# A change to a kernel

A Trainium2 kernel in Tile. Each change is traced through the code before it is run; then its result is given, and at the end why.

## The inputs

From the reference program:

~~~python
D_MODEL = 1024
BATCH = 1
SEQ = 256
DEPTH = 1
F32 = jnp.float32
MEM_LEN = 256
DIFF_HEADS = 8
DIFF_HEAD_DIM = 64
DIFF_V_DIM = 2 * DIFF_HEAD_DIM
ROPE_THETA = 500000.0
ROT_DIM = DIFF_HEAD_DIM // 4
Q_BLOCK = 128
GDN_HEADS = 8
GDN_HEAD_DIM = 128
CONV_WIDTH = 4
CHUNK = 64
MEM_HEADS = 4
MEM_HEAD_DIM = D_MODEL // MEM_HEADS
N_EXPERTS = 32
TOP_K = 4
EXPERT_FF = D_MODEL
SWIGLU_LIMIT = 7.0
SWIGLU_ALPHA = 1.702
EXPERT_BLOCK = 128
DEEPNORM_ALPHA = (2 * DEPTH) ** 0.25
DEEPNORM_BETA = (8 * DEPTH) ** -0.25
DIFF_QK_W = DIFF_HEADS * 2 * DIFF_HEAD_DIM
DIFF_V_W = DIFF_HEADS * DIFF_V_DIM
GDN_W = GDN_HEADS * GDN_HEAD_DIM
IN_SPLITS = (DIFF_QK_W, DIFF_QK_W, DIFF_V_W, GDN_W, GDN_W, GDN_W, GDN_W,
             GDN_HEADS, GDN_HEADS, D_MODEL, D_MODEL)
IN_PROJ_W = 3 * DIFF_QK_W + 4 * GDN_W + 2 * GDN_HEADS + 2 * D_MODEL
kernel_name = "hybrid_diffattn_gdn_moe_deepnorm"
~~~

The reference program's inputs, by name, type and shape:

~~~text
x: float32 [1, 256, 1024]
mem: float32 [1, 256, 1024]
positions: int32 [1, 256]
w_in: float32 [1, 1024, 9232]
diff_lambda_q1: float32 [1, 64]
diff_lambda_k1: float32 [1, 64]
diff_lambda_q2: float32 [1, 64]
diff_lambda_k2: float32 [1, 64]
diff_subln_g: float32 [1, 128]
w_diff_o: float32 [1, 1024, 1024]
gdn_conv_w: float32 [1, 4, 3072]
gdn_A_log: float32 [1, 8]
gdn_dt_bias: float32 [1, 8]
gdn_norm_g: float32 [1, 128]
w_gdn_o: float32 [1, 1024, 1024]
w_mix_o: float32 [1, 1024, 1024]
ln1_g: float32 [1, 1024]
ln1_b: float32 [1, 1024]
w_cq: float32 [1, 1024, 1024]
w_ck: float32 [1, 1024, 1024]
w_cv: float32 [1, 1024, 1024]
w_co: float32 [1, 1024, 1024]
ln2_g: float32 [1, 1024]
ln2_b: float32 [1, 1024]
w_router: float32 [1, 1024, 32]
b_router: float32 [1, 32]
w_exp_in: float32 [1, 32, 1024, 2048]
b_exp_in: float32 [1, 32, 2048]
w_exp_out: float32 [1, 32, 1024, 1024]
b_exp_out: float32 [1, 32, 1024]
ln3_g: float32 [1, 1024]
ln3_b: float32 [1, 1024]
~~~

## The kernel

This version passes the check below. Parts that the changes do not touch are left out, as marked.

~~~python
import math
from contextlib import ExitStack
import numpy as np
import concourse.bacc as bacc
import concourse.bass as bass
import concourse.tile as tile
from concourse import mybir
from concourse.bass_utils import run_bass_kernel_spmd
from concourse.masks import make_identity
from concourse._compat import with_exitstack
F32 = mybir.dt.float32
F32R = mybir.dt.float32r
BF16 = mybir.dt.bfloat16
I32 = mybir.dt.int32
U32 = mybir.dt.uint32
AF = mybir.ActivationFunctionType
OP = mybir.AluOpType
AX = mybir.AxisListType
P = 128
D = 1024
T = 256
NT = T // P
KT = D // P
E = 32
CAP = 64
HD = 8
NB = (2, 3, 3)
ALPHA = 2.0 ** 0.25
LAMBDA_INIT = 0.8 - 0.6 * math.exp(0.0)
NEG = -1.0e30
ROPE_THETA = 500000.0
ROT = 16
DQ, DK, DV, GQ, GK, GV, GZ, GB, GA, GTA, GTB = (
    0, 1024, 2048, 3072, 4096, 5120, 6144, 7168, 7176, 7184, 8208)
@with_exitstack
def layer_kernel(ctx, tc, a, out, dbg=None):
    nc = tc.nc
    dbg = dbg or {}
    def probe(name, src):
        if name in dbg:
            nc.sync.dma_start(dbg[name], src)
    PSUM = bass.MemoryType.PSUM
    left, right = ExitStack(), ExitStack()
    def pool(stack, name, bufs=1, side="left"):
        return stack.enter_context(tc.tile_pool(name=name, bufs=bufs, side=side, reuse_waits="tile"))
    stP = ExitStack()
    pg = stP.enter_context(tc.tile_pool(name="pg", bufs=NB[0], space=PSUM))
    pj = stP.enter_context(tc.tile_pool(name="pj", bufs=NB[1], space=PSUM))
    pp = stP.enter_context(tc.tile_pool(name="pp", bufs=NB[2], space=PSUM))
    keep = pool(ctx, "keep")
    ring = pool(ctx, "ring", bufs=3)
    def gbank(name):
        return pg.tile([P, 512], F32, tag="pg", name=name)
    def jbank(name):
        return pj.tile([P, 512], F32, tag="pj", name=name)
    def bank(name):
        return pp.tile([P, 512], F32, tag="pp", name=name)
    def v4(ps):
        return ps.rearrange("p (u c) -> p u c", u=4)
    def v2(ps, n=2):
        return ps.rearrange("p (u c) -> p u c", u=2)
    stW = ExitStack()
    wk = pool(stW, "wk", side="right")
    tp = pool(stW, "tp", bufs=2, side="right")
    hl = pool(stW, "hl", bufs=2, side="right")
    stA = ExitStack()
    A0 = pool(stA, "A0")
    w_in = a["w_in"]
    def wchunk(view, name):
        w = ring.tile([P, 8, 512], F32, tag="ring", name=name)
        nc.sync.dma_start(w, view)
        return w
    def sq(name, half):
        return a[name][0].rearrange("(k p) n -> p k n", p=P)[:, :, half * 512:half * 512 + 512]
    def split_load(dst, src, name):
        h, l = dst
        view = src.rearrange("(k p) t -> p k t", p=P)
        for q in range(4):
            raw = tp.tile([P, 2, T], F32, tag="u", name=f"{name}raw{q}")
            ks = slice(2 * q, 2 * q + 2)
            nc.sync.dma_start(raw, view[:, ks, :])
            nc.scalar.activation(h[:, ks, :], raw, AF.Copy)
            nc.vector.tensor_tensor(l[:, ks, :], raw, h[:, ks, :], op=OP.subtract)
    def hl_tile(p, tag, name):
        t = p.tile([P, 2, 8, T], F32R, tag=tag, name=name)
        return t[:, 0], t[:, 1]
    xT = hl_tile(A0, "xT", "xT")
    split_load(xT, a["xT"], "xT")
    w_abr = wk.tile([P, KT, 16], F32, name="w_abr")
    nc.gpsimd.dma_start(w_abr, a["w_ab"])
    convw = wk.tile([P, 24, 4], F32, name="convw")
    nc.gpsimd.dma_start(convw, a["conv_wT"].rearrange("p (b w) -> p b w", w=4))
    alog = wk.tile([P, HD], F32, name="alog")
    nc.gpsimd.dma_start(alog, a["gdn_A_log"].to_broadcast([P, HD]))
    dtb = wk.tile([P, HD], F32, name="dtb")
    nc.gpsimd.dma_start(dtb, a["gdn_dt_bias"].to_broadcast([P, HD]))
    posi = wk.tile([P, NT], I32, name="posi")
    nc.gpsimd.dma_start(posi, a["positions"].rearrange("o (t p) -> p (o t)", p=P))
    lamv = wk.tile([P, 4, 64], F32, name="lamv")
    for i, nm in enumerate(("diff_lambda_q1", "diff_lambda_k1", "diff_lambda_q2", "diff_lambda_k2")):
        nc.gpsimd.dma_start(lamv[:, i, :], a[nm].to_broadcast([P, 64]))
    gng = wk.tile([P, 1], F32, name="gng")
    nc.gpsimd.dma_start(gng, a["gdn_norm_g"].rearrange("o p -> p o"))
    slg = wk.tile([P, 1], F32, name="slg")
    nc.gpsimd.dma_start(slg, a["diff_subln_g"].rearrange("o p -> p o"))
    ident = keep.tile([P, P], F32, name="ident")
    make_identity(nc, ident)
    iota_s = keep.tile([P, T], F32, name="iota_s")
    nc.gpsimd.iota(iota_s, pattern=[[1, T]], base=0, channel_multiplier=0,
                   allow_small_or_imprecise_dtypes=True)
    Gt = keep.tile([P, NT, E], F32, name="Gt")
    posm = keep.tile([P, NT, E], F32, name="posm")
    cnt_i = keep.tile([1, E], I32, name="cnt_i")
    identb = wk.tile([P, P], BF16, name="identb")
    nc.vector.tensor_copy(identb, ident)
    ones = wk.tile([P, P], F32, name="ones")
    nc.vector.memset(ones, 1.0)
    rmc = wk.tile([P, P], F32, name="rmc")
    nc.gpsimd.iota(rmc, pattern=[[1, P]], base=0, channel_multiplier=-1,
                   allow_small_or_imprecise_dtypes=True)
    upper = wk.tile([P, P], F32, name="upper")
    nc.vector.tensor_scalar(upper, rmc, 0.0, None, op0=OP.is_ge)
    iota_e = wk.tile([P, E], F32, name="iota_e")
    nc.gpsimd.iota(iota_e, pattern=[[1, E]], base=0, channel_multiplier=0,
                   allow_small_or_imprecise_dtypes=True)
    def rsqrt(p, v, n, tag, steps=3):
        h = p.tile([P, n], I32, tag=tag + "h", name=tag + "h")
        nc.vector.tensor_scalar(h, v.bitcast(I32), 1, None, op0=OP.arith_shift_right)
        s = p.tile([P, n], I32, tag=tag + "s", name=tag + "s")
        nc.vector.tensor_scalar(s, h, -1.0, float(0x5F3759DF), op0=OP.mult, op1=OP.add)
        y = s.bitcast(F32)
        t = p.tile([P, n], F32, tag=tag + "t", name=tag + "t")
        r = p.tile([P, n], F32, tag=tag + "r", name=tag + "r")
        for _ in range(steps):
# ... lines 135 to 139 left out
    def addmask(name, cond, fill):
        f = tp.tile([P, P], F32, tag="same", name=name + "f")
        nc.vector.tensor_scalar(f, rmc, 0.0, fill, op0=cond, op1=OP.mult)
        b = wk.tile([P, P], BF16, name=name)
        nc.vector.tensor_copy(b, f)
        return b
# ... lines 146 to 148 left out
    pidx = wk.tile([P, 1], I32, name="pidx")
    nc.gpsimd.iota(pidx, pattern=[[0, 1]], base=0, channel_multiplier=1)
    fidx = tp.tile([P, P], I32, tag="u", name="fidx")
    nc.gpsimd.iota(fidx, pattern=[[1, P]], base=0, channel_multiplier=0)
    pf = wk.tile([P, 1], F32, name="pf")
    pi2 = wk.tile([P, 1], I32, name="pi2")
    LV = [1, 2, 4, 8, 16, 32, 64]
    MT = {}
    prev = None
    for s in LV + [128]:
        sh = int(math.log2(s))
        fi2 = tp.tile([P, P], I32, tag="th", name=f"fi2_{s}")
# ... lines 161 to 163 left out
        b = tp.tile([P, P], F32, tag="same", name=f"same{s}")
        nc.vector.tensor_copy(b, fi2)
        nc.vector.tensor_scalar(b, b, pf, None, op0=OP.is_equal)
        if s > 1:
            m = wk.tile([P, P], F32, name=f"MT{s // 2}")
            nc.vector.tensor_tensor(m, b, prev, op=OP.subtract)
            if s == 2:
                M1 = wk.tile([P, P], F32, name="M1")
# ... lines 172 to 177 left out
    lprod = tp.tile([P, 2, 64], F32, tag="th", name="lprod")
    nc.vector.tensor_tensor(lprod[:, 0, :], lamv[:, 0, :], lamv[:, 1, :], op=OP.mult)
    nc.vector.tensor_tensor(lprod[:, 1, :], lamv[:, 2, :], lamv[:, 3, :], op=OP.mult)
    lsum = wk.tile([P, 2], F32, name="lsum")
    nc.vector.tensor_reduce(lsum, lprod, axis=AX.X, op=OP.add)
    nc.scalar.activation(lsum, lsum, AF.Exp)
    nlam = wk.tile([P, 1], F32, name="nlam")
# ... lines 185 to 188 left out
    posf = wk.tile([P, NT], F32, name="posf")
    nc.vector.tensor_copy(posf, posi)
    invf = np.power(np.float32(ROPE_THETA), -np.arange(0, ROT, 2, dtype=np.float32) / np.float32(ROT))
    ang = wk.tile([P, NT, 8], F32, name="ang")
    for i in range(8):
        nc.vector.tensor_scalar(ang[:, :, i], posf, float(invf[i]), None, op0=OP.mult)
    rr = wk.tile([P, NT, 8], F32, name="rr")
    rn = wk.tile([P, NT, 8], F32, name="rn")
    MAGIC = 12582912.0
    TWO_PI = 2.0 * math.pi
# ... lines 199 to 209 left out
    PI_LO = 3.1415925
    nc.vector.tensor_scalar(rr, rr, PI_LO, -PI_LO, op0=OP.min, op1=OP.max)
    nc.vector.tensor_scalar(rn, rn, PI_LO, -PI_LO, op0=OP.min, op1=OP.max)
    sin = wk.tile([P, NT, 8], F32, name="sin")
    cos = wk.tile([P, NT, 8], F32, name="cos")
    nc.scalar.activation(sin, rr, AF.Sin)
    nc.scalar.activation(cos, rn, AF.Sin)
    def split(raw, shape, name):
        h = hl.tile(shape, F32R, tag="wh", name=name + "h")
        l = hl.tile(shape, F32R, tag="wl", name=name + "l")
        nc.scalar.activation(h, raw, AF.Copy)
        nc.vector.tensor_tensor(l, raw, h, op=OP.subtract)
        return h, l
    def proj_fm(ps, src, w, cb, name):
        h, l = split(w[:, :, cb * P:(cb + 1) * P], [P, KT, P], f"{name}{cb}")
        for k in range(KT):
            nc.tensor.matmul(ps, h[:, k, :], src[0][:, k, :], start=k == 0, stop=False)
            nc.tensor.matmul(ps, h[:, k, :], src[1][:, k, :], start=False, stop=False)
            nc.tensor.matmul(ps, l[:, k, :], src[0][:, k, :], start=False, stop=k == KT - 1)
# ... lines 229 to 242 left out
    beta = wk.tile([P, NT, HD], F32, name="beta")
    gdec = wk.tile([P, NT, HD], F32, name="gdec")
    ab = wk.tile([P, NT, 16], F32, name="ab")
    w_ab = wk.tile([P, 2, KT, 16], F32R, tag="w_ab", name="w_ab")
# ... lines 247 to 251 left out
        sl = ps_ab[:, t * 16:t * 16 + 16]
# ... lines 253 to 260 left out
    spx = wk.tile([P, NT, HD], F32, name="spx")
    spa = wk.tile([P, NT, HD], F32, name="spa")
    spu = wk.tile([P, NT, HD], F32, name="spu")
# ... lines 264 to 281 left out
    Gc = wk.tile([P, NT, HD], F32, name="Gc")
    Gn = wk.tile([P, NT, HD], F32, name="Gn")
    eG = wk.tile([P, NT, HD], F32, name="eG")
    eGl = wk.tile([P, NT, HD], F32, name="eGl")
# ... lines 286 to 295 left out
    gp = pool(stA1, "gp", bufs=1)
    def split_evac(dst, hs, ts, ps, scale, name):
        h, l = dst[0][:, hs, ts], dst[1][:, hs, ts]
        nc.scalar.activation(h, ps, AF.Copy, scale=scale)
        nc.vector.scalar_tensor_tensor(l, ps, scale, h, op0=OP.mult, op1=OP.subtract)
    def bmask(m):
        return m[:, None, :].to_broadcast([P, 4, P])
    units = [(hl_, c) for hl_ in range(2) for c in range(2)]
    def gdn_proj(g):
        res = []
        ws = [wchunk(w_in[2 * g], f"w_g{g}0"), wchunk(w_in[2 * g + 1], f"w_g{g}1")]
        for i in range(3):
            dst = gp.tile([P, 2, T], F32, tag="qkv"[i] + "T", bufs=2, name=f"{'qkv'[i]}T{g}")
            u = tp.tile([P, 2, T], F32, tag="u", name=f"u{g}{i}")
# ... lines 310 to 319 left out
            th = tp.tile([P, 2, T], F32, tag="th", name=f"th{g}{i}")
# ... lines 321 to 323 left out
        zs = gp.tile([P, NT, 2 * P], F32, tag="zs", bufs=2, name=f"zs{g}")
# ... lines 325 to 330 left out
    def gdn_chain(g, QT, KTt, VT, zs):
        H = [2 * g, 2 * g + 1]
        Hs = slice(2 * g, 2 * g + 2)
        ps_n = gbank(f"ps_n{g}")
        for i, src in enumerate((QT, KTt)):
            s2 = tp.tile([P, 2, T], F32, tag="th", name=f"s2_{i}{g}")
# ... lines 337 to 342 left out
        ss = gp.tile([P, 2, NT, 2], F32, tag="ss", name=f"ss{g}")
# ... lines 344 to 347 left out
        bk = gp.tile([P, NT, 2], F32, tag="bk", name=f"bk{g}")
        nc.vector.tensor_tensor(bk, beta[:, :, Hs], rk, op=OP.mult)
        bk2 = gp.tile([P, NT, 2], F32, tag="bk2", name=f"bk2{g}")
        nc.vector.tensor_tensor(bk2, bk, rk, op=OP.mult)
        nbkg = gp.tile([P, 2], F32, tag="nbkg", name=f"nbkg{g}")
# ... lines 353 to 359 left out
        qkT = gp.tile([P, 4, P], F32, tag="qkT", name=f"qkT{g}")
# ... lines 361 to 369 left out
        L = gp.tile([P, 4, P], F32, tag="L", name=f"L{g}")
# ... lines 371 to 380 left out
        Tm = gp.tile([P, 4, P], F32, tag="Tm", name=f"Tm{g}")
        R = gp.tile([P, 4, P], F32, tag="R", name=f"R{g}")
        ps = gbank(f"ps_lt{g}")
        for u in range(4):
            nc.tensor.transpose(ps[:, u * P:(u + 1) * P], L[:, u, :], ident)
        W = gp.tile([P, 4, P], F32, tag="W", name=f"W{g}")
        nc.vector.tensor_tensor(W, v4(ps), bmask(MT[1]), op=OP.mult)
        nc.vector.tensor_tensor(R, bmask(ident), W, op=OP.subtract)
        nc.vector.tensor_tensor(Tm, L, bmask(M1), op=OP.mult)
        nc.vector.tensor_tensor(Tm, bmask(ident), Tm, op=OP.subtract)
# ... lines 391 to 393 left out
        kx = gp.tile([P, 4, P], F32, tag="kx", name=f"kx{g}")
# ... lines 395 to 400 left out
        vb = gp.tile([P, 4, P], F32, tag="vb", name=f"vb{g}")
# ... lines 402 to 409 left out
        for s in LV[1:]:
# ... lines 411 to 413 left out
            W = gp.tile([P, 4, P], F32, tag="W", name=f"W{g}_{s}")
# ... lines 415 to 424 left out
        go = gp.tile([P, NT, 2, P], F32, tag="go", name=f"go{g}")
# ... lines 426 to 431 left out
        vw = gp.tile([P, 4, P], F32, tag="vw", name=f"vw{g}")
# ... lines 433 to 439 left out
        S = gp.tile([P, 2, P], F32, tag="S", name=f"S{g}")
# ... lines 441 to 450 left out
        v1 = gp.tile([P, 2, P], F32, tag="v1", name=f"v1{g}")
# ... lines 452 to 460 left out
        gss = gp.tile([P, NT, 2], F32, tag="gss", name=f"gss{g}")
        for c in range(NT):
            for hh in range(2):
                j = tp.tile([P, P], F32, tag="same", name=f"gj{g}{c}{hh}")
                nc.scalar.activation(j, go[:, c, hh, :], AF.Square, accum_out=gss[:, c, hh:hh + 1])
        rq2 = gp.tile([P, NT, 2], F32, tag="rq2", name=f"rq2{g}")
# ... lines 467 to 470 left out
        gsc = gp.tile([P, NT, 2], F32, tag="gsc", name=f"gsc{g}")
# ... lines 472 to 476 left out
        ps = gbank(f"ps_goT{g}")
# ... lines 478 to 481 left out
    def diff_v(g2):
        w = wchunk(w_in[12 + g2], f"w_dv{g2}")
        dv = dp.tile([P, NT, 512], F32, tag="dv", name=f"dv{g2}")
        pss = proj_tm(xT, w, 0, 512, f"dv{g2}")
        for t in range(NT):
            nc.scalar.activation(dv[:, t], pss[t], AF.Copy)
        return dv
    def diff_qk(g):
        w = wchunk(w_in[8 + g], f"w_d{g}")
        dT = dp.tile([P, 4, T], F32, tag="dT", name=f"dT{g}")
        pss = proj_tm(xT, w, 0, 512, f"d{g}")
        for t in range(NT):
            nm = f"d{g}{t}"
            tok = dp.tile([P, 512], F32, tag="tok", name="tok" + nm)
# ... lines 496 to 500 left out
            r4 = dp.tile([P, 4, 8, 8], F32, tag="r4", bufs=1, name="r4" + nm)
# ... lines 502 to 514 left out
    def diff_attn(g, dT, dv):
        do = dp.tile([P, NT, 2, P], F32, tag="do", bufs=1, name=f"do{g}")
        dss = dp.tile([P, NT, 2], F32, tag="dss", bufs=1, name=f"dss{g}")
        for hh in range(2):
            h = 2 * g + hh
            ex = dp.tile([P, 2, 2, T], F32, tag="ex", name=f"ex{h}")
            mx = dp.tile([P, 2, 2], F32, tag="mx", name=f"mx{h}")
            se = dp.tile([P, 2, 2], F32, tag="se", name=f"se{h}")
# ... lines 523 to 539 left out
            for t in range(NT):
# ... lines 541 to 544 left out
                for kb in range(t + 1):
                    nc.tensor.transpose(ps[:, (t + kb) * P:(t + kb + 1) * P], ex[:, t, 0, kb * P:(kb + 1) * P],
                                        ident)
            pT = dp.tile([P, 3, P], F32, tag="pT", name=f"pT{h}")
            nc.vector.tensor_copy(pT, ps[:, 0:384].rearrange("p (u c) -> p u c", u=3))
            po = bank(f"ps_do{h}")
            hs = slice((h % 4) * P, (h % 4 + 1) * P)
            nc.tensor.matmul(po[:, 0:P], pT[:, 0, :], dv[:, 0, hs], start=True, stop=True)
            nc.tensor.matmul(po[:, P:T], pT[:, 1, :], dv[:, 0, hs], start=True, stop=False)
            nc.tensor.matmul(po[:, P:T], pT[:, 2, :], dv[:, 1, hs], start=False, stop=True)
            for t in range(NT):
                j = tp.tile([P, P], F32, tag="same", name=f"dj{h}{t}")
# ... lines 557 to 559 left out
        drs = rsqrt(dp, dss.rearrange("p t h -> p (t h)"), 4, "drs").rearrange("p (t h) -> p t h", t=NT)
        ps = bank(f"ps_doT{g}")
        for hh in range(2):
            for t in range(NT):
                nc.vector.tensor_scalar(do[:, t, hh, :], do[:, t, hh, :], drs[:, t, hh:hh + 1], None, op0=OP.mult)
                nc.tensor.transpose(ps[:, hh * T + t * P:hh * T + (t + 1) * P], do[:, t, hh, :], ident)
        split_evac(doT, slice(2 * g, 2 * g + 2), slice(0, T), v2(ps), slg, f"doT{g}")
    cur = gdn_proj(0)
    dv = None
    for g in range(4):
# ... lines 570 to 574 left out
        if g < 3:
            cur = gdn_proj(g + 1)
    for nm, t in (("goT", goT), ("doT", doT)):
        probe(nm + "h", t[0].bitcast(F32))
        probe(nm + "l", t[1].bitcast(F32))
    stA1.close()
    stM = ExitStack()
    mp_ = pool(stM, "mp_", side="right")
    ga = pool(stA, "ga")
    mT = hl_tile(mp_, "mT", "mT")
    gates = []
    for i in range(2):
        gt = ga.tile([P, 8, T], F32, tag=f"gate{i}", name=f"gate{i}")
        gates.append(gt)
    def fm_pairs(src, view, name, done):
        for half in range(2):
            w = wchunk(view(half), f"w_{name}{half}")
            for pr in range(2):
                ps = jbank(f"ps_{name}{half}{pr}")
                for j in range(2):
                    proj_fm(ps[:, j * T:(j + 1) * T], src, w, pr * 2 + j, f"w{name}{half}")
                j0 = half * 4 + pr * 2
                done(slice(j0, j0 + 2), v2(ps))
    for i in range(2):
        fm_pairs(xT, lambda half: w_in[14 + 2 * i + half], f"gt{i}",
                 lambda js, ps: nc.scalar.activation(gates[i][:, js, :], ps, AF.Tanh, scale=0.5))
    def merge_a(js, ps):
        nc.vector.scalar_tensor_tensor(gates[0][:, js, :], gates[0][:, js, :], 1.0, ps, op0=OP.add, op1=OP.mult)
    def merge_b(js, ps):
        g0, g1 = gates[0][:, js, :], gates[1][:, js, :]
        nc.vector.scalar_tensor_tensor(g1, g1, 1.0, ps, op0=OP.add, op1=OP.mult)
        nc.vector.tensor_tensor(g0, g0, g1, op=OP.add)
        split_evac(mT, js, slice(0, T), g0, 0.5, "mT")
    fm_pairs(doT, lambda half: sq("w_diff_o", half), "diffo", merge_a)
    fm_pairs(goT, lambda half: sq("w_gdn_o", half), "gdno", merge_b)
    stA.close()
    late = pool(ctx, "late")
    ring2 = pool(ctx, "ring2", bufs=2)
    x2 = late.tile([P, NT, D], F32, name="x2")
    acc = late.tile([P, NT, D], F32, name="acc")
    bp = pool(stM, "bp", side="right")
    def load_ln(name, p, tag):
        gb = p.tile([P, 2, D], F32, tag=tag, name=name + "_gb")
        nc.gpsimd.dma_start(gb[:, 0], a[name + "_g"].to_broadcast([P, D]))
        nc.gpsimd.dma_start(gb[:, 1], a[name + "_b"].to_broadcast([P, D]))
        return gb
    def layer_norm(p, r, gb, dst):
        st = p.tile([P, 2, 6], F32, tag="ln_st", name="ln_st")
        for i in range(2):
            nc.vector.bn_stats(st[:, i, :], r[:, i * 512:(i + 1) * 512])
        mv = p.tile([P, 2], F32, tag="ln_mv", name="ln_mv")
        nc.vector.bn_aggr(mv, st.rearrange("p a b -> p (a b)"))
        ve = p.tile([P, 1], F32, tag="ln_ve", name="ln_ve")
        nc.vector.tensor_scalar(ve, mv[:, 1:2], 1e-5, None, op0=OP.add)
        rs = rsqrt(p, ve, 1, "ln")
        nc.vector.tensor_scalar(r, r, mv[:, 0:1], rs, op0=OP.subtract, op1=OP.mult)
        nc.vector.tensor_tensor(r, r, gb[:, 0], op=OP.mult)
        nc.vector.tensor_tensor(dst, r, gb[:, 1], op=OP.add)
    def residual(src, wname, res, ln, dst):
        for half in range(2):
            w = wchunk(sq(wname, half), f"{wname}{half}")
            pss = proj_tm(src, w, 0, 512, f"{wname}{half}")
            hs = slice(half * 512, half * 512 + 512)
            for t in range(NT):
                nc.vector.scalar_tensor_tensor(dst[:, t, hs], res[:, t, hs], ALPHA, pss[t],
                                               op0=OP.mult, op1=OP.add)
        for t in range(NT):
            layer_norm(wk, dst[:, t], ln, dst[:, t])
    xt = bp.tile([P, NT, D], F32, tag="xt", name="xt")
    nc.gpsimd.dma_start(xt, a["x"][0].rearrange("(t p) d -> p t d", p=P))
    x1 = bp.tile([P, NT, D], F32, tag="x1", name="x1")
    residual(mT, "w_mix_o", xt, load_ln("ln1", bp, "ln"), x1)
    probe("x1", x1)
    memT = hl_tile(bp, "memT", "memT")
    split_load(memT, a["memT"], "memT")
    mkT = bp.tile([P, 8, T], F32, tag="mkT", name="mkT")
    fm_pairs(memT, lambda half: sq("w_ck", half), "ck",
             lambda js, ps: nc.scalar.activation(mkT[:, js, :], ps, AF.Copy))
    mv_ = bp.tile([P, NT, D], F32, tag="mv", name="mv_")
    for half in range(2):
        w = wchunk(sq("w_cv", half), f"w_cv{half}")
        pss = proj_tm(memT, w, 0, 512, f"cv{half}")
        for t in range(NT):
            nc.scalar.activation(mv_[:, t, half * 512:half * 512 + 512], pss[t], AF.Copy)
    x1T = hl_tile(mp_, "mT", "x1T")
    for t in range(NT):
        for hq in range(2):
            ps = bank(f"ps_x1T{t}{hq}")
            for u in range(4):
                k = hq * 4 + u
                nc.tensor.transpose(ps[:, u * P:(u + 1) * P], x1[:, t, k * P:(k + 1) * P], ident)
            split_evac(x1T, slice(hq * 4, hq * 4 + 4), slice(t * P, (t + 1) * P), v4(ps), 1.0, "x1T")
    cqT = bp.tile([P, 8, T], F32, tag="xt", name="cqT")
    fm_pairs(x1T, lambda half: sq("w_cq", half), "cq",
             lambda js, ps: nc.scalar.activation(cqT[:, js, :], ps, AF.Copy, scale=1.0 / 16.0))
    coT = hl_tile(bp, "memT", "coT")
    for h in range(4):
        ps = bank(f"ps_cs{h}")
        for t in range(NT):
            for b in range(2):
                nc.tensor.matmul(ps[:, t * T:(t + 1) * T], cqT[:, 2 * h + b, t * P:(t + 1) * P],
                                 mkT[:, 2 * h + b, :], start=b == 0, stop=b == 1)
        mx = wk.tile([P, 2], F32, tag="cmx", name=f"cmx{h}")
        se = wk.tile([P, 2], F32, tag="cse", name=f"cse{h}")
        ex = tp.tile([P, 2, T], F32, tag="u", name=f"cex{h}")
        nc.vector.tensor_reduce(mx, v2(ps), axis=AX.X, op=OP.max, negate=True)
# ... lines 681 to 684 left out
        for t in range(NT):
            nc.vector.tensor_scalar(ex[:, t], ex[:, t], se[:, t:t + 1], None, op0=OP.mult)
        ps = bank(f"ps_cpT{h}")
        for t in range(NT):
            for kb in range(2):
                nc.tensor.transpose(ps[:, (kb * 2 + t) * P:(kb * 2 + t + 1) * P],
                                    ex[:, t, kb * P:(kb + 1) * P], ident)
        pT = tp.tile([P, 2, T], F32, tag="th", name=f"cpT{h}")
        nc.vector.tensor_copy(pT, v2(ps))
        ps = bank(f"ps_co{h}")
        for b in range(2):
            j = 2 * h + b
            for kb in range(2):
                nc.tensor.matmul(ps[:, b * T:(b + 1) * T], mv_[:, kb, j * P:(j + 1) * P], pT[:, kb, :],
                                 start=kb == 0, stop=kb == 1)
        split_evac(coT, slice(2 * h, 2 * h + 2), slice(0, T), v2(ps), 1.0, f"coT{h}")
    residual(coT, "w_co", x1, load_ln("ln2", bp, "ln"), x2)
    probe("x2", x2)
    x2T = bp.tile([P, 8, T], F32, tag="mkT", name="x2T")
    for t in range(NT):
        for hq in range(2):
            ps = bank(f"ps_x2T{t}{hq}")
            for u in range(4):
                k = hq * 4 + u
                nc.tensor.transpose(ps[:, u * P:(u + 1) * P], x2[:, t, k * P:(k + 1) * P], ident)
            nc.scalar.activation(x2T[:, hq * 4:hq * 4 + 4, t * P:(t + 1) * P], v4(ps), AF.Copy)
    wr = wk.tile([P, KT, E], F32, tag="w_ab", name="wr")
    nc.gpsimd.dma_start(wr, a["w_router"][0].rearrange("(k p) e -> p k e", p=P))
    br = bp.tile([P, E], F32, name="br")
    nc.gpsimd.dma_start(br, a["b_router"].to_broadcast([P, E]))
    b2 = bp.tile([E, D], F32, tag="mv", name="b2")
    nc.gpsimd.dma_start(b2, a["b_exp_out"][0])
    Mk = bp.tile([P, NT, E], F32, name="Mk")
    for t in range(NT):
        ps = bank(f"ps_r{t}")
        for k in range(KT):
            nc.tensor.matmul(ps[:, :E], x2T[:, k, t * P:(t + 1) * P], wr[:, k, :], start=k == 0,
                             stop=k == KT - 1)
        lg = bp.tile([P, E], F32, tag="lg", name=f"lg{t}")
        nc.vector.tensor_tensor(lg, ps[:, :E], br, op=OP.add)
        m8 = bp.tile([P, 8], F32, tag="m8", name=f"m8{t}")
        i8 = bp.tile([P, 8], U32, tag="i8", name=f"i8{t}")
        nc.vector.max(m8, lg)
        nc.vector.max_index(i8, m8, lg)
        i8f = bp.tile([P, 8], F32, tag="i8f", name=f"i8f{t}")
        nc.vector.tensor_copy(i8f, i8)
        nm = bp.tile([P, 1], F32, tag="nm", name=f"nm{t}")
        nc.vector.tensor_scalar(nm, m8[:, 0:1], -1.0, None, op0=OP.mult)
        e4 = bp.tile([P, 4], F32, tag="e4", name=f"e4{t}")
        s4 = bp.tile([P, 1], F32, tag="s4", name=f"s4{t}")
        nc.scalar.activation(e4, m8[:, 0:4], AF.Exp, bias=nm, accum_out=s4)
        nc.vector.reciprocal(s4, s4)
        nc.vector.tensor_scalar(e4, e4, s4, None, op0=OP.mult)
        oh = bp.tile([P, E], F32, tag="oh", name=f"oh{t}")
        for j in range(4):
            nc.vector.tensor_scalar(oh, iota_e, i8f[:, j:j + 1], None, op0=OP.is_equal)
            if j == 0:
                nc.vector.tensor_copy(Mk[:, t], oh)
                nc.vector.tensor_scalar(Gt[:, t], oh, e4[:, j:j + 1], None, op0=OP.mult)
            else:
                nc.vector.tensor_tensor(Mk[:, t], Mk[:, t], oh, op=OP.add)
                nc.vector.scalar_tensor_tensor(Gt[:, t], oh, e4[:, j:j + 1], Gt[:, t], op0=OP.mult, op1=OP.add)
    ps = bank("ps_pos")
    nc.tensor.matmul(ps[:, 0:E], upper, Mk[:, 0], start=True, stop=True)
    nc.tensor.matmul(ps[:, E:2 * E], ones, Mk[:, 0], start=True, stop=False)
    nc.tensor.matmul(ps[:, E:2 * E], upper, Mk[:, 1], start=False, stop=True)
    nc.vector.tensor_tensor(posm.rearrange("p t e -> p (t e)"), ps[:, 0:2 * E],
                            Mk.rearrange("p t e -> p (t e)"), op=OP.mult)
    nc.vector.tensor_scalar(posm, posm, -1.0, None, op0=OP.add)
    nc.tensor.matmul(ps[0:1, 128:128 + E], ones[:, 0:1], Mk[:, 0], start=True, stop=False)
    nc.tensor.matmul(ps[0:1, 128:128 + E], ones[:, 0:1], Mk[:, 1], start=False, stop=True)
    nc.vector.tensor_copy(cnt_i, ps[0:1, 128:128 + E])
    probe("Gt", Gt)
    probe("posm", posm)
    gT = bp.tile([E, T], F32, tag="xt", name="gT")
    ps = bank("ps_gT")
    for t in range(NT):
        nc.tensor.transpose(ps[:E, t * P:(t + 1) * P], Gt[:, t], ident)
    nc.vector.tensor_copy(gT, ps[:E, :T])
    for t in range(NT):
        for half in range(2):
            hs = slice(half * 512, half * 512 + 512)
            ps = bank(f"ps_b2{t}{half}")
            nc.tensor.matmul(ps, gT[:, t * P:(t + 1) * P], b2[:, hs], start=True, stop=True)
            nc.vector.scalar_tensor_tensor(acc[:, t, hs], x2[:, t, hs], ALPHA, ps, op0=OP.mult, op1=OP.add)
    stM.close()
    stW.close()
    stP.close()
    pg = ctx.enter_context(tc.tile_pool(name="pg2", bufs=4, space=PSUM))
    pp = ctx.enter_context(tc.tile_pool(name="pp2", bufs=4, space=PSUM))
    stE = ExitStack()
    mp = pool(stE, "mp", side="right")
    md = pool(stE, "md", bufs=2, side="right")
    ring3 = pool(ctx, "ring3", bufs=4)
    b1 = mp.tile([E, 2 * D], F32, name="b1")
    nc.gpsimd.dma_start(b1, a["b_exp_in"][0])
    nslot = [0]
    RINGS = ((ring, "ring"),) * 3 + ((ring2, "ring2"),) * 2 + ((ring3, "ring3"),) * 4
    def echunk(shape, view, name):
        p, tag = RINGS[nslot[0] % len(RINGS)]
        nslot[0] += 1
        w = p.tile(shape, F32, tag=tag, name=name)
        nc.sync.dma_start(w, view)
        return w
    def gather(oh, n, name):
        xg = md.tile([P, KT, n], F32, tag=f"xg{n}", bufs=2 if n > CAP else 1, name=name)
        per = 512 // n
        for k0 in range(0, KT, per):
            ps = bank(name + f"p{k0}")
            for k in range(k0, k0 + per):
                for t in range(NT):
                    nc.tensor.matmul(ps[:, (k - k0) * n:(k - k0 + 1) * n], x2[:, t, k * P:(k + 1) * P],
                                     oh[:, t, :], start=t == 0, stop=t == NT - 1)
            nc.scalar.activation(xg[:, k0:k0 + per, :], ps.rearrange("p (k n) -> p k n", n=n), AF.Copy)
        return xg
    def expert_block(e, w1, w2, xg, ct, nm):
        pgt = gbank("pgt" + nm)
        pup = gbank("pup" + nm)
        sel = ident[0:E, e:e + 1].to_broadcast([E, CAP])
        for i, ps in enumerate((pgt, pup)):
            for j in range(2):
                nc.tensor.matmul(ps[j * CAP:(j + 1) * CAP, :], sel,
                                 b1[:, i * D + j * 512:i * D + j * 512 + 512], start=True, stop=False)
        for k in range(KT):
            w = w1[k // 2][:, k % 2, :]
            for i, ps in enumerate((pgt, pup)):
                for j in range(2):
                    nc.tensor.matmul(ps[j * CAP:(j + 1) * CAP, :], xg[:, k, :],
                                     w[:, i * D + j * 512:i * D + j * 512 + 512],
                                     start=False, stop=k == KT - 1)
        def h_tile(n):
            return md.tile([P, 512], F32, tag="h", bufs=4, name=n + nm)
        hg, hu, th = h_tile("hg"), h_tile("hu"), h_tile("th")
        nc.vector.tensor_scalar(hg, pgt, 7.0, None, op0=OP.min)
        nc.vector.tensor_scalar(hu, pup, 7.0, -7.0, op0=OP.min, op1=OP.max)
        nc.scalar.activation(th, hg, AF.Tanh, scale=0.851)
        nc.vector.scalar_tensor_tensor(hu, hu, 1.0, hg, op0=OP.add, op1=OP.mult)
        nc.vector.scalar_tensor_tensor(hu, th, 1.0, hu, op0=OP.add, op1=OP.mult)
        pt = bank("pt" + nm)
        for u in range(4):
            nc.tensor.transpose(pt[:, u * P:(u + 1) * P], hu[:, u * P:(u + 1) * P], ident)
        at = h_tile("at")
        at = at.rearrange("p (u c) -> p u c", u=4)
        nc.scalar.activation(at, v4(pt), AF.Copy, scale=0.5)
        py = bank("py" + nm)
        for k in range(KT):
            lhs = at[:, k % 4, (k // 4) * CAP:(k // 4 + 1) * CAP]
            for j in range(2):
                nc.tensor.matmul(py[j * CAP:(j + 1) * CAP, :], lhs,
                                 w2[k // 4][:, k % 4, j * 512:(j + 1) * 512],
                                 start=k == 0, stop=k == KT - 1)
        y = h_tile("y")
        nc.scalar.activation(y, py, AF.Copy)
        for t in range(NT):
            for j in range(2):
                pc = bank(f"pc{t}{j}" + nm)
                rows = slice(j * CAP, (j + 1) * CAP)
                nc.tensor.matmul(pc, ct[rows, t * P:(t + 1) * P], y[rows, :], start=True, stop=True)
                hs = slice(j * 512, j * 512 + 512)
                nc.vector.tensor_tensor(acc[:, t, hs], acc[:, t, hs], pc, op=OP.add)
    def onehot(e, n, base, cap, nm):
        oh = md.tile([P, NT, n, cap], F32, tag=f"oh{n}", bufs=1, name="oh" + nm)
        og = md.tile([P, NT, n, 2, cap], F32, tag=f"og{n}", bufs=1, name="og" + nm)
        for t in range(NT):
            nc.vector.tensor_tensor(oh[:, t], posm[:, t, e:e + n, None].to_broadcast([P, n, cap]),
                                    iota_s[:, None, base:base + cap].to_broadcast([P, n, cap]), op=OP.is_equal)
            for j in range(2):
                nc.vector.tensor_tensor(og[:, t, :, j, :], oh[:, t],
                                        Gt[:, t, e:e + n, None].to_broadcast([P, n, cap]), op=OP.mult)
        return oh, og
    def gate_rows(og, i, nm):
        ps = bank("pct" + nm)
        for t in range(NT):
            nc.tensor.transpose(ps[:, t * P:(t + 1) * P], og[:, t, i].rearrange("p a s -> p (a s)"), ident)
        ct = md.tile([P, T], F32, tag="ct", name="ct" + nm)
        nc.vector.tensor_copy(ct, ps[:, :T])
        return ct
    def extra_block(e, w1, w2, b):
        nm = f"x{e}_{b}"
        oh, og = onehot(e, 1, b * CAP, CAP, nm)
        xg = gather(oh[:, :, 0, :], CAP, "xg" + nm)
        expert_block(e, w1, w2, xg, gate_rows(og, 0, nm), nm)
    w1v = a["w_exp_in"][0]
    w2v = a["w_exp_out"][0]
    GRP = 2
    for e in range(E):
        if e % GRP == 0:
            oh, og = onehot(e, GRP, 0, CAP, f"g{e}")
            xg = gather(oh.rearrange("p t n s -> p t (n s)"), GRP * CAP, f"xg{e}")
        w1 = [echunk([P, 2, 2 * D], w1v[e, 2 * P * c:2 * P * (c + 1), :].rearrange("(k p) n -> p k n", p=P),
                     f"w1_{e}_{c}") for c in range(4)]
        w2 = [echunk([P, 4, D], w2v[e, 4 * P * c:4 * P * (c + 1), :].rearrange("(k p) n -> p k n", p=P),
                     f"w2_{e}_{c}") for c in range(2)]
        i = e % GRP
        expert_block(e, w1, w2, xg[:, :, i * CAP:(i + 1) * CAP], gate_rows(og, i, f"{e}"), f"{e}")
        cnt = nc.values_load(cnt_i[0:1, e:e + 1])
        with tc.If(cnt > CAP):
            extra_block(e, w1, w2, 1)
            with tc.If(cnt > 2 * CAP):
                extra_block(e, w1, w2, 2)
                extra_block(e, w1, w2, 3)
    ln3 = load_ln("ln3", ring, "ring")
    for t in range(NT):
        layer_norm(mp, acc[:, t], ln3, acc[:, t])
        nc.sync.dma_start(out[0, t * P:(t + 1) * P, :], acc[:, t])
    stE.close()
_PLAIN = ["x", "positions", "diff_lambda_q1", "diff_lambda_k1", "diff_lambda_q2", "diff_lambda_k2",
          "diff_subln_g", "w_diff_o", "gdn_A_log", "gdn_dt_bias", "gdn_norm_g", "w_gdn_o", "w_mix_o",
          "ln1_g", "ln1_b", "w_cq", "w_ck", "w_cv", "w_co", "ln2_g", "ln2_b", "w_router", "b_router",
          "w_exp_in", "b_exp_in", "w_exp_out", "b_exp_out", "ln3_g", "ln3_b"]
def layout(inputs):
    arr = {n: np.ascontiguousarray(inputs[n]) for n in _PLAIN}
# ... lines 897 to 908 left out
    cols = np.concatenate(cols)
    arr["w_in"] = np.ascontiguousarray(w[:, cols].reshape(KT, P, 18, 512).transpose(2, 1, 0, 3))
    arr["w_ab"] = np.ascontiguousarray(w[:, GB:GB + 16].reshape(KT, P, 16).transpose(1, 0, 2))
    return arr
def build(arr, dbg_shapes=None):
    nc = bacc.Bacc("TRN2", target_bir_lowering=False, num_devices=1)
    a = {n: nc.dram_tensor(f"in_{n}_dram", v.shape, mybir.dt.from_np(v.dtype), kind="ExternalInput").ap()
         for n, v in arr.items()}
    out = nc.dram_tensor("out_0_dram", (1, T, D), F32, kind="ExternalOutput").ap()
    dbg = {n: nc.dram_tensor(f"dbg_{n}", s, F32, kind="ExternalOutput").ap()
           for n, s in (dbg_shapes or {}).items()}
    with tile.TileContext(nc) as tc:
        layer_kernel(tc, a, out, dbg)
    return nc
def kernel(**inputs):
    arr = layout(inputs)
    nc = build(arr)
    r = run_bass_kernel_spmd(nc, [{f"in_{n}_dram": v for n, v in arr.items()}], core_ids=[0])
    return r.results[0]["out_0_dram"]
~~~

## The check

Each version is built for the chip and then run in the instruction-level simulator with its race detector on. The run must end, and the outputs must be finite and agree with the reference within bounds. A version can fail by a data race, a semaphore race, a deadlock, NaN or inf, wrong values, a read of memory that it has not written, or a refusal by the build. The simulator fills memory that was never written with NaN and refuses most reads of bytes that still belong to an earlier tile. Tile gives a tile its slot at its first write; tiles of one tag take their slots in the order in which the code first writes them, while other ready work may be reordered; a deadlock over slots is found when the kernel is built.

## Change 1, to the kernel above

~~~diff
--- before.py
+++ after.py
@@ -25,6 +25,7 @@
 CAP = 64
 HD = 8
 NB = (2, 3, 3)
+NRING = (3, 2, 4)
 ALPHA = 2.0 ** 0.25
 LAMBDA_INIT = 0.8 - 0.6 * math.exp(0.0)
 NEG = -1.0e30
@@ -48,7 +49,7 @@
     pj = stP.enter_context(tc.tile_pool(name="pj", bufs=NB[1], space=PSUM))
     pp = stP.enter_context(tc.tile_pool(name="pp", bufs=NB[2], space=PSUM))
     keep = pool(ctx, "keep")
-    ring = pool(ctx, "ring", bufs=3)
+    ring = pool(ctx, "ring", bufs=NRING[0])
     def gbank(name):
         return pg.tile([P, 512], F32, tag="pg", name=name)
     def jbank(name):
@@ -609,10 +610,23 @@
     fm_pairs(goT, lambda half: sq("w_gdn_o", half), "gdno", merge_b)
     stA.close()
     late = pool(ctx, "late")
-    ring2 = pool(ctx, "ring2", bufs=2)
+    ring2 = pool(ctx, "ring2", bufs=NRING[1])
     x2 = late.tile([P, NT, D], F32, name="x2")
     acc = late.tile([P, NT, D], F32, name="acc")
     bp = pool(stM, "bp", side="right")
+    b1 = late.tile([3 * E, 2 * D], BF16, name="b1")
+    sel3 = late.tile([3 * E, E], BF16, name="sel3")
+    braw = ring2.tile([3 * E, 2 * D], F32, tag="ring2", name="braw")
+    for i in range(3):
+        rows = slice(i * E, (i + 1) * E)
+        nc.gpsimd.dma_start(braw[rows, :], a["b_exp_in"][0])
+        nc.vector.tensor_copy(sel3[rows, :], ident[rows, rows])
+    nc.vector.tensor_copy(b1, braw)
+    for i in (1, 2):
+        for j in range(i, 3):
+            rows = slice(j * E, (j + 1) * E)
+            nc.vector.tensor_tensor(braw[rows, :], braw[rows, :], b1[rows, :], op=OP.subtract)
+            nc.vector.tensor_copy(b1[rows, :], braw[rows, :])
     def load_ln(name, p, tag):
         gb = p.tile([P, 2, D], F32, tag=tag, name=name + "_gb")
         nc.gpsimd.dma_start(gb[:, 0], a[name + "_g"].to_broadcast([P, D]))
@@ -642,7 +656,7 @@
             layer_norm(wk, dst[:, t], ln, dst[:, t])
     xt = bp.tile([P, NT, D], F32, tag="xt", name="xt")
     nc.gpsimd.dma_start(xt, a["x"][0].rearrange("(t p) d -> p t d", p=P))
-    x1 = bp.tile([P, NT, D], F32, tag="x1", name="x1")
+    x1 = acc
     residual(mT, "w_mix_o", xt, load_ln("ln1", bp, "ln"), x1)
     probe("x1", x1)
     memT = hl_tile(bp, "memT", "memT")
@@ -773,13 +787,10 @@
     pg = ctx.enter_context(tc.tile_pool(name="pg2", bufs=4, space=PSUM))
     pp = ctx.enter_context(tc.tile_pool(name="pp2", bufs=4, space=PSUM))
     stE = ExitStack()
-    mp = pool(stE, "mp", side="right")
     md = pool(stE, "md", bufs=2, side="right")
-    ring3 = pool(ctx, "ring3", bufs=4)
-    b1 = mp.tile([E, 2 * D], F32, name="b1")
-    nc.gpsimd.dma_start(b1, a["b_exp_in"][0])
+    ring3 = pool(ctx, "ring3", bufs=NRING[2])
     nslot = [0]
-    RINGS = ((ring, "ring"),) * 3 + ((ring2, "ring2"),) * 2 + ((ring3, "ring3"),) * 4
+    RINGS = ((ring, "ring"),) * NRING[0] + ((ring2, "ring2"),) * NRING[1] + ((ring3, "ring3"),) * NRING[2]
     def echunk(shape, view, name):
         p, tag = RINGS[nslot[0] % len(RINGS)]
         nslot[0] += 1
@@ -797,95 +808,113 @@
                                      oh[:, t, :], start=t == 0, stop=t == NT - 1)
             nc.scalar.activation(xg[:, k0:k0 + per, :], ps.rearrange("p (k n) -> p k n", n=n), AF.Copy)
         return xg
-    def expert_block(e, w1, w2, xg, ct, nm):
+    def h_tile(name):
+        return md.tile([P, 512], F32, tag="h", bufs=3, name=name)
+    def expert_ff(e, w1, w2, xg, swap, nm):
         pgt = gbank("pgt" + nm)
         pup = gbank("pup" + nm)
-        sel = ident[0:E, e:e + 1].to_broadcast([E, CAP])
+        sel = sel3[:, e:e + 1].to_broadcast([3 * E, CAP])
         for i, ps in enumerate((pgt, pup)):
             for j in range(2):
                 nc.tensor.matmul(ps[j * CAP:(j + 1) * CAP, :], sel,
                                  b1[:, i * D + j * 512:i * D + j * 512 + 512], start=True, stop=False)
-        for k in range(KT):
-            w = w1[k // 2][:, k % 2, :]
+        for c in range(4):
             for i, ps in enumerate((pgt, pup)):
-                for j in range(2):
-                    nc.tensor.matmul(ps[j * CAP:(j + 1) * CAP, :], xg[:, k, :],
-                                     w[:, i * D + j * 512:i * D + j * 512 + 512],
-                                     start=False, stop=k == KT - 1)
-        def h_tile(n):
-            return md.tile([P, 512], F32, tag="h", bufs=4, name=n + nm)
-        hg, hu, th = h_tile("hg"), h_tile("hu"), h_tile("th")
+                for kk in range(2):
+                    for j in range(2):
+                        nc.tensor.matmul(ps[j * CAP:(j + 1) * CAP, :], xg[:, 2 * c + kk, :],
+                                         w1[c][:, kk, i * D + j * 512:i * D + j * 512 + 512],
+                                         start=False, stop=c == 3 and kk == 1)
+        hg, th, hu = h_tile("hg" + nm), h_tile("th" + nm), h_tile("hu" + nm)
         nc.vector.tensor_scalar(hg, pgt, 7.0, None, op0=OP.min)
+        nc.scalar.activation(th, hg, AF.Tanh, scale=0.851)
+        nc.vector.scalar_tensor_tensor(hg, th, 1.0, hg, op0=OP.add, op1=OP.mult)
         nc.vector.tensor_scalar(hu, pup, 7.0, -7.0, op0=OP.min, op1=OP.max)
-        nc.scalar.activation(th, hg, AF.Tanh, scale=0.851)
         nc.vector.scalar_tensor_tensor(hu, hu, 1.0, hg, op0=OP.add, op1=OP.mult)
-        nc.vector.scalar_tensor_tensor(hu, th, 1.0, hu, op0=OP.add, op1=OP.mult)
         pt = bank("pt" + nm)
         for u in range(4):
             nc.tensor.transpose(pt[:, u * P:(u + 1) * P], hu[:, u * P:(u + 1) * P], ident)
-        at = h_tile("at")
-        at = at.rearrange("p (u c) -> p u c", u=4)
+        at = h_tile("at" + nm).rearrange("p (u c) -> p u c", u=4)
         nc.scalar.activation(at, v4(pt), AF.Copy, scale=0.5)
         py = bank("py" + nm)
         for k in range(KT):
             lhs = at[:, k % 4, (k // 4) * CAP:(k // 4 + 1) * CAP]
             for j in range(2):
+                hf = 1 - j if swap else j
                 nc.tensor.matmul(py[j * CAP:(j + 1) * CAP, :], lhs,
-                                 w2[k // 4][:, k % 4, j * 512:(j + 1) * 512],
+                                 w2[k // 4][:, k % 4, hf * 512:(hf + 1) * 512],
                                  start=k == 0, stop=k == KT - 1)
-        y = h_tile("y")
-        nc.scalar.activation(y, py, AF.Copy)
-        for t in range(NT):
-            for j in range(2):
-                pc = bank(f"pc{t}{j}" + nm)
-                rows = slice(j * CAP, (j + 1) * CAP)
-                nc.tensor.matmul(pc, ct[rows, t * P:(t + 1) * P], y[rows, :], start=True, stop=True)
-                hs = slice(j * 512, j * 512 + 512)
-                nc.vector.tensor_tensor(acc[:, t, hs], acc[:, t, hs], pc, op=OP.add)
-    def onehot(e, n, base, cap, nm):
-        oh = md.tile([P, NT, n, cap], F32, tag=f"oh{n}", bufs=1, name="oh" + nm)
-        og = md.tile([P, NT, n, 2, cap], F32, tag=f"og{n}", bufs=1, name="og" + nm)
-        for t in range(NT):
-            nc.vector.tensor_tensor(oh[:, t], posm[:, t, e:e + n, None].to_broadcast([P, n, cap]),
-                                    iota_s[:, None, base:base + cap].to_broadcast([P, n, cap]), op=OP.is_equal)
-            for j in range(2):
-                nc.vector.tensor_tensor(og[:, t, :, j, :], oh[:, t],
-                                        Gt[:, t, e:e + n, None].to_broadcast([P, n, cap]), op=OP.mult)
-        return oh, og
-    def gate_rows(og, i, nm):
+        return py
+    def add_out(ct, y, rows, t, half, nm):
+        pc = bank(f"pc{t}{half}" + nm)
+        nc.tensor.matmul(pc, ct[rows, t * P:(t + 1) * P], y[rows, :], start=True, stop=True)
+        hs = slice(half * 512, half * 512 + 512)
+        nc.vector.tensor_tensor(acc[:, t, hs], acc[:, t, hs], pc, op=OP.add)
+    def gate_rows(og, sl, nm, tag):
         ps = bank("pct" + nm)
         for t in range(NT):
-            nc.tensor.transpose(ps[:, t * P:(t + 1) * P], og[:, t, i].rearrange("p a s -> p (a s)"), ident)
-        ct = md.tile([P, T], F32, tag="ct", name="ct" + nm)
+            nc.tensor.transpose(ps[:, t * P:(t + 1) * P], og[:, t, sl].rearrange("p a s -> p (a s)"), ident)
+        ct = md.tile([P, T], F32, tag=tag, bufs=1, name=tag + nm)
         nc.vector.tensor_copy(ct, ps[:, :T])
         return ct
+    def onehot(experts, base, nm):
+        n, e = len(experts), experts[0]
+        oh = md.tile([P, NT, n, CAP], F32, tag=f"oh{n}", bufs=1, name="oh" + nm)
+        og = md.tile([P, NT, n + 1, CAP], F32, tag=f"og{n}", bufs=1, name="og" + nm)
+        for t in range(NT):
+            nc.vector.tensor_tensor(oh[:, t], posm[:, t, e:e + n, None].to_broadcast([P, n, CAP]),
+                                    iota_s[:, None, base:base + CAP].to_broadcast([P, n, CAP]), op=OP.is_equal)
+            nc.vector.tensor_tensor(og[:, t, 0:n], oh[:, t],
+                                    Gt[:, t, e:e + n, None].to_broadcast([P, n, CAP]), op=OP.mult)
+            nc.vector.tensor_copy(og[:, t, n], og[:, t, 0])
+        return oh, og
     def extra_block(e, w1, w2, b):
         nm = f"x{e}_{b}"
-        oh, og = onehot(e, 1, b * CAP, CAP, nm)
+        oh, og = onehot([e], b * CAP, nm)
         xg = gather(oh[:, :, 0, :], CAP, "xg" + nm)
-        expert_block(e, w1, w2, xg, gate_rows(og, 0, nm), nm)
+        ct = gate_rows(og, slice(0, 2), nm, "ctx")
+        py = expert_ff(e, w1, w2, xg, False, nm)
+        y = h_tile("y" + nm)
+        nc.scalar.activation(y, py, AF.Copy)
+        for t in range(NT):
+            for half in range(2):
+                add_out(ct, y, slice(half * CAP, (half + 1) * CAP), t, half, nm)
     w1v = a["w_exp_in"][0]
     w2v = a["w_exp_out"][0]
-    GRP = 2
-    for e in range(E):
-        if e % GRP == 0:
-            oh, og = onehot(e, GRP, 0, CAP, f"g{e}")
-            xg = gather(oh.rearrange("p t n s -> p t (n s)"), GRP * CAP, f"xg{e}")
-        w1 = [echunk([P, 2, 2 * D], w1v[e, 2 * P * c:2 * P * (c + 1), :].rearrange("(k p) n -> p k n", p=P),
-                     f"w1_{e}_{c}") for c in range(4)]
-        w2 = [echunk([P, 4, D], w2v[e, 4 * P * c:4 * P * (c + 1), :].rearrange("(k p) n -> p k n", p=P),
-                     f"w2_{e}_{c}") for c in range(2)]
-        i = e % GRP
-        expert_block(e, w1, w2, xg[:, :, i * CAP:(i + 1) * CAP], gate_rows(og, i, f"{e}"), f"{e}")
-        cnt = nc.values_load(cnt_i[0:1, e:e + 1])
-        with tc.If(cnt > CAP):
-            extra_block(e, w1, w2, 1)
-            with tc.If(cnt > 2 * CAP):
-                extra_block(e, w1, w2, 2)
-                extra_block(e, w1, w2, 3)
+    def prepare(pr):
+        oh, og = onehot([2 * pr, 2 * pr + 1], 0, f"g{pr}")
+        xg = gather(oh.rearrange("p t n s -> p t (n s)"), 2 * CAP, f"xg{pr}")
+        return xg, og
+    nxt = prepare(0)
+    for pr in range(E // 2):
+        xg, og = nxt
+        Y = [md.tile([P, 512], F32, tag=f"Y{i}", bufs=1, name=f"Y{i}_{pr}") for i in range(2)]
+        for i in range(2):
+            e = 2 * pr + i
+            w1 = [echunk([P, 2, 2 * D], w1v[e, 2 * P * c:2 * P * (c + 1), :].rearrange("(k p) n -> p k n", p=P),
+                         f"w1_{e}_{c}") for c in range(4)]
+            w2 = [echunk([P, 4, D], w2v[e, 4 * P * c:4 * P * (c + 1), :].rearrange("(k p) n -> p k n", p=P),
+                         f"w2_{e}_{c}") for c in range(2)]
+            py = expert_ff(e, w1, w2, xg[:, :, i * CAP:(i + 1) * CAP], i == 1, f"{e}")
+            for j in range(2):
+                rows = slice(j * CAP, (j + 1) * CAP)
+                nc.scalar.activation(Y[j ^ i][rows, :], py[rows, :], AF.Copy)
+            if i == 1:
+                cts = [gate_rows(og, slice(j, j + 2), f"{pr}_{j}", f"ct{j}") for j in range(2)]
+                if pr + 1 < E // 2:
+                    nxt = prepare(pr + 1)
+            cnt = nc.values_load(cnt_i[0:1, e:e + 1])
+            with tc.If(cnt > CAP):
+                extra_block(e, w1, w2, 1)
+                with tc.If(cnt > 2 * CAP):
+                    extra_block(e, w1, w2, 2)
+                    extra_block(e, w1, w2, 3)
+        for t in range(NT):
+            for half in range(2):
+                add_out(cts[half], Y[half], slice(0, P), t, half, f"{pr}")
     ln3 = load_ln("ln3", ring, "ring")
     for t in range(NT):
-        layer_norm(mp, acc[:, t], ln3, acc[:, t])
+        layer_norm(md, acc[:, t], ln3, acc[:, t])
         nc.sync.dma_start(out[0, t * P:(t + 1) * P, :], acc[:, t])
     stE.close()
 _PLAIN = ["x", "positions", "diff_lambda_q1", "diff_lambda_k1", "diff_lambda_q2", "diff_lambda_k2",
~~~

### Trace

1. Hunks in order.
   - `NRING = (3, 2, 4)`: names ring depths that were literals.
   - `late` gains `b1` [96, 2048] BF16 and `sel3` [96, 32] BF16. `braw` [96, 2048] F32 borrows tag `ring2`. Three gpsimd DMAs and a set of vector ops fill them.
   - `x1 = acc` replaces a `bp` tile.
   - Pool `mp` and the old F32 `b1` go; the last layer norm takes scratch from `md`.
   - `expert_ff`: bias through `sel3`, matmul order by `c`, tag `h` with 3 slots, a `swap` of output halves.
   - `gate_rows`, `onehot`, `extra_block`: `og` is [P, NT, n+1, CAP]; tags `ct0`, `ct1`, `ctx`.
   - Main loop by pairs: `Y0`/`Y1`, `prepare(pr + 1)` ahead, `add_out` with K=128 after both experts.

2. Ring constants. `NRING` gives 3+2+4 = 9, so `RINGS` is the same list as before. Closed.

3. Who writes `b1` and `sel3` before the first read? For i = 0, 1, 2 `rows` is 0:32, 32:64, 64:96; each DMA puts all 32 bias rows there, and `sel3[rows, :]` gets `ident[rows, rows]`, a 32×32 identity. `nc.vector.tensor_copy(b1, braw)` then rounds all 96 rows to bf16. At i=1, j=1 and j=2 subtract that rounding and store the rounded residue; at i=2, j=2 subtracts and rounds again. The row groups end as high, middle and low parts. Column e of `sel3` has ones at rows e, 32+e and 64+e, so the matmul sums the three parts in FP32 PSUM: the bias to about 24 bits. All 96 rows of both operands are written.

4. Are these operands legal? The two-input subtract reads `braw[rows]` and `b1[rows]`, which start on the same partition (32 or 64), so the quadrant hazard in the Trainium skill's VectorE page does not arise. The in-place output equals its input exactly, and `tensor_tensor` has no 2-port mode there. The bias matmul is BF16 by BF16, K=96 from partition 0, N=512, into F32 PSUM: one bank. Its F32 successors only add into the same FP32 words. Closed.

5. Does `braw` collide with the weight stream? It takes one of the two `ring2` slots at 8 KiB; the weight tiles are 16 KiB. Its last accessor is the final `tensor_copy` to `b1[64:96]`, and everything on which that depends stands earlier in the program. The later `echunk` DMA waits for the release of that tile. No later instruction is needed to free it, so there is no slot cycle.

6. Does `x1 = acc` lose data? `residual(mT, ...)` writes `acc`. Readers are the `ps_x1T` transposes and `residual(coT, "w_co", x1, ...)`, which writes `x2`. The first overwrite is `nc.vector.scalar_tensor_tensor(acc[:, t, hs], x2[:, t, hs], ALPHA, ps, ...)`. It depends on the finished `x2`, which already consumed `x1`; the transposes are tracked as earlier readers. No `x1` read follows. Closed by that line.

7. Space. In the middle phase `late` grows by 4 KiB plus 64 bytes and `bp` drops 8 KiB. In the expert phase, `md` before: xg128 8, xg64 2, h 8, oh2 1, og2 2, oh1 0.5, og1 1, ct 2 = 24.5 KiB, and `mp` held 8 KiB of bias. After: 8 + 2 + 6 + 1 + 1.5 + 0.5 + 1 + ct0/ct1 2 + ctx 1 + Y 4 = 27 KiB, plus about 4.1 KiB in `late`. That is 31.1 against 32.5. The tiny norm tiles now have two buffers, which adds seven small tiles, under 1 KiB even at 128 bytes each. No growth overall.

8. Does tag `h` with 3 slots block? First writes run `hg`, `th`, `hu`, `at`. `at` needs a free slot; `th` is last read by the multiply into `hg`, and `hg` by the multiply into `hu`, which precedes the transposes that feed `at`. Next expert: `hg`, `th` and `hu` need three free slots; the old `hg` and `th` are already read, the old `hu` is free after four transposes, and `at` after the `py` matmuls. In `extra_block` a fifth tile, `y`, needs a slot, also free by then: `hg`, `th` and `hu` are already read. Every release stands before the write that needs it.

9. Is the activation still the same? `th` reads `hg` before `hg` is rewritten as (th+1)·hg; then `hu` = (hu+1)·hg. The product matches the old one, with the 0.5 still in `at`.

10. Accumulation flags. The loop order is c, i, kk, j; each of `pgt` and `pup` has one group on partitions 0–63 and another on 64–127. Per the Trainium skill's PSUM page, `first_mm` clears only the quadrants written, so j=1's start does not clear j=0's bits. `stop` falls at c=3, kk=1, the eighth K step. `w1[c][:, kk]` equals the old `w1[k // 2][:, k % 2]`, and `xg[:, 2 * c + kk, :]` matches it.

11. Do the swapped halves meet the right gates? For i=0, `Y[0][0:64]` gets half 0 and `Y[1][64:128]` half 1 of the even expert. For i=1, `hf = 1 - j` puts half 1 on `py[0:64]`, stored in `Y[1][0:64]`, and half 0 on `py[64:128]`, stored in `Y[0][64:128]`. So Y0 = (even, odd) for half 0 and Y1 = (odd, even) for half 1. `og` holds (even, odd, even): `slice(0, 2)` gives ct0 rows (even, odd), and `slice(1, 3)` gives ct1 (odd, even). `add_out(cts[half], Y[half], slice(0, P), ...)` sums both experts correctly. Empty slots have zero gate rows and finite Y.

12. Extra blocks: n=1, so `og` is (e, e) and `slice(0, 2)` yields both row groups; `swap` is False, so rows `half * CAP` carry that half. The largest base is 192, and 192+64 = 256 fits `iota_s`.

13. Does looking ahead overwrite live tiles? At pr=0, i=1, `gate_rows` reads `og` before `prepare(1)` writes the single `og2` slot; `xg` uses the second buffer. At pr=1, `prepare(2)` reuses xg slot 0, whose readers ended with pair 0. At pr=15 `pr + 1 < E // 2` is false. `Y0`, `Y1`, `ct0`, `ct1` have one slot each, are read by `add_out` before the next pair writes, and no `If` body allocates those tags. Both halves of each Y are written, unconditionally, before the K=128 matmul reads them.

14. Weight slots: expert 1 uses tile indices 6–11; index 9 returns to expert 0's first slot, whose last reader is inside expert 0's `If`, placed before it. Order holds through pair 15. PSUM remains 4+4 banks, and each `bank` tile is drained by a consumer before five more are demanded.

15. Final norm: `layer_norm(md, ...)` uses new tags in a pool still open until `stE.close()`. `rsqrt` is partly left out, but it takes the pool as an argument. Closed.

16. Weighing: no step leaves an unwritten read, slot cycle, illegal operand or wrong index. The riskiest new access is the K=128 `add_out` with rotated halves, closed by `Y[j ^ i][rows, :]` paired with `slice(j, j + 2)`. Next is the BF16 bias split, closed by the two-level subtraction. The remaining doubt is an unknown builder rule on the step-0 BF16 stationary operand. The forecast is a pass.

Verdict before the run: it passes the check (chance of passing: 88 in 100).

### Result

The version passed the check.

## Why change 1 passed

A near version deadlocked:

~~~text
DeadlockException: Deadlock detected!
Tile ogg2_7462 (needed by I-7464, InstTensorTensor from kernel.py::867) is waiting for a slot of tag 'og2' of pool 'md' (bufs=1); all of that tag's slots are held by ogg1_6527.
Tile ohg3_8396 (needed by I-8398, InstTensorTensor from kernel.py::865) is waiting for a slot of tag 'oh2' of pool 'md' (bufs=1); all of that tag's slots are held by ohg2_7461.
Tile ct0x1_1_6593 (needed by I-6562, BassTileConditionalBlock from kernel.py::907) is waiting for a slot of tag 'ct0' of pool 'md' (bufs=1); all of that tag's slots are held by ct00_0_6519.
[cut]
~~~

From that version to this one:

~~~diff
--- before.py
+++ after.py
@@ -873,5 +873,5 @@
         oh, og = onehot([e], b * CAP, nm)
         xg = gather(oh[:, :, 0, :], CAP, "xg" + nm)
-        ct = gate_rows(og, slice(0, 2), nm, "ct0")
+        ct = gate_rows(og, slice(0, 2), nm, "ctx")
         py = expert_ff(e, w1, w2, xg, False, nm)
         y = h_tile("y" + nm)
~~~

The place that the near version breaks is the single slot of a gate tag across the `If` bodies. At i == 1, `cts = [gate_rows(og, slice(j, j + 2), f"{pr}_{j}", f"ct{j}") for j in range(2)]` fills `ct0` and `ct1`. They stay held until `add_out(cts[half], Y[half], slice(0, P), t, half, f"{pr}")`, written after the `If`. `gate_rows` allocates with `bufs=1`, so a body that wants `ct0` would need a slot freed only by code behind that body.

`ct = gate_rows(og, slice(0, 2), nm, "ctx")` gives the extra blocks a tag of their own, and no other call takes it.

The near version differs in that one string, `"ct0"`. Its message names the pair: `ct0x1_1_6593`, needed by the conditional block I-6562, waits while `ct00_0_6519` holds the slot. Expert 1 is pair 0 with i = 1, the first `If` reached with `cts` live. The waits on `ogg1_6527` and `ohg2_7461` are likely knock-on: later pairs' tiles queued behind the stopped block.

The rule, from the message: a block's tile cannot get a slot while all slots of its tag are held. The code supplies the holder's later reader.

On a chip. No chip run of this version is shown, and a pass in the simulator leaves that open.

The trace in hindsight. The forecast was right. Step 13 decided it: "no `If` body allocates those tags" is true because of `"ctx"`, and is exactly what the near version breaks. Step 16 ranked the K=128 `add_out` as riskiest and did not single out the tag.

One miscount: step 14, "before five more are demanded". `pp2` has four slots, so the fourth later `bank` tile can already need the slot; the printed consumers come before that, so its conclusion stands.

The space sum in step 7 recounts to 24.5 and 27 KiB. Step 15 rested partly on `rsqrt`, partly left out. The result settles, for the build and simulator, step 16's doubt over the step-0 BF16 stationary operand.

To carry over. When a conditional block takes a tile from a one-slot tag, check whether a tile of that tag, written before the block, is still read after it by work that cannot be reordered ahead of the block; if so, the block can deadlock, and a different tag, as here, is a cure.
